# A change to a kernel

A Trainium2 kernel in Tile for eight cores. Each change is traced through the code before it is run; then its result is given, and at the end why.

## The inputs

From the reference program:

~~~python
D_MODEL = 2048
BATCH = 1
SEQ = 256
DEPTH = 1
CHUNK = 64
Q_BLOCK = 128
ATT_HEADS = 4
ATT_HEAD_DIM = 128
ATT_V_DIM = 2 * ATT_HEAD_DIM
ATT_WIDTH = ATT_HEADS * ATT_V_DIM
ROPE_THETA = 10000.0
CONV_CH = D_MODEL - ATT_WIDTH
CONV_WIDTH = 31
QK_COLS = ATT_HEADS * 2 * ATT_HEAD_DIM
IN_COLS = 2 * QK_COLS + ATT_WIDTH + 2 * CONV_CH
MIX_WIDTH = ATT_WIDTH + CONV_CH
FFN_HIDDEN = int(math.ceil(8 * D_MODEL / 3 / 256) * 256)
EPS = 1e-6
LN_EPS = 1e-5
kernel_name = "hybrid_diffattn_conformerconv_block"
_drawn_inputs = setup_float32
def setup_float32(seed: int = 0) -> dict:
    key = jax.random.key(0)
    ks = jax.random.split(key, 20)
    f32 = jnp.float32
    L = DEPTH
    d = ATT_HEAD_DIM
    nrm = lambda k, shape, s: jax.random.normal(k, shape, f32) * s
    return {
        "x": jax.random.normal(ks[0], (BATCH, SEQ, D_MODEL), f32),
        "norm1_g": 1.0 + nrm(ks[1], (L, D_MODEL), 0.02),
        "w_in": nrm(ks[2], (L, D_MODEL, IN_COLS), D_MODEL ** -0.5),
        "q_norm_g": 1.0 + nrm(ks[3], (L, d), 0.02),
        "k_norm_g": 1.0 + nrm(ks[4], (L, d), 0.02),
        "lambda_q1": nrm(ks[5], (L, d), 0.1),
        "lambda_k1": nrm(ks[6], (L, d), 0.1),
        "lambda_q2": nrm(ks[7], (L, d), 0.1),
        "lambda_k2": nrm(ks[8], (L, d), 0.1),
        "subln_g": 1.0 + nrm(ks[9], (L, ATT_V_DIM), 0.02),
        "conv_w": nrm(ks[10], (L, CONV_WIDTH, 1, CONV_CH), CONV_WIDTH ** -0.5),
        "conv_b": nrm(ks[11], (L, CONV_CH), 0.02),
        "conv_ln_g": 1.0 + nrm(ks[12], (L, CONV_CH), 0.02),
        "conv_ln_b": nrm(ks[13], (L, CONV_CH), 0.02),
        "w_out": nrm(ks[14], (L, MIX_WIDTH, D_MODEL), MIX_WIDTH ** -0.5),
        "norm2_g": 1.0 + nrm(ks[15], (L, D_MODEL), 0.02),
        "w_gate": nrm(ks[16], (L, D_MODEL, FFN_HIDDEN), D_MODEL ** -0.5),
        "w_up": nrm(ks[17], (L, D_MODEL, FFN_HIDDEN), D_MODEL ** -0.5),
        "w_down": nrm(ks[18], (L, FFN_HIDDEN, D_MODEL), FFN_HIDDEN ** -0.5),
    }
def setup_float32(seed=0):
    import zlib
    import numpy as np
    out = dict(_drawn_inputs(seed))
    spreads = {}
    factors = {'norm1_g': 2.857,
     'q_norm_g': 5.88,
     'k_norm_g': 5.66,
     'lambda_k2': 3.823,
     'subln_g': 5.333,
     'conv_b': 3.369,
     'conv_ln_g': 6.362,
     'conv_ln_b': 7.004,
     'norm2_g': 4.373}
    for name, (base, spread) in spreads.items():
        noise = np.random.default_rng([zlib.crc32(name.encode()), seed]).standard_normal(out[name].shape)
        drawn = base * np.exp(spread * noise) if base else spread * noise
        out[name] = __import__('jax').numpy.asarray(drawn.astype(out[name].dtype))
    for name, factor in factors.items():
        out[name] = (out[name] * factor).astype(out[name].dtype)
    return out
def setup_inputs():
    return {k: jnp.asarray(v).astype(jnp.bfloat16) for k, v in setup_float32(0).items()}
~~~

## The kernel

This version passes the check below.

~~~python
import numpy as np
import concourse.bass as bass
from concourse import mybir
BF = mybir.dt.bfloat16
F32 = mybir.dt.float32
ALU = mybir.AluOpType
ACTF = mybir.ActivationFunctionType
AX = mybir.AxisListType
S8 = ("core_a", "core_b", "hbm")
NT = 31
EPS = 1e-6
LN_EPS = 1e-5
def input_shard_spec():
    return {
        "conv_w": (None, None, None, S8),
        "conv_b": (None, S8),
        "conv_ln_g": (None, S8),
        "conv_ln_b": (None, S8),
        "w_out": (None, None, S8),
        "norm2_g": (None, S8),
        "w_gate": (None, None, S8),
        "w_up": (None, None, S8),
        "w_down": (None, S8, None),
    }
def _tables():
    d = 128
    inv = 10000.0 ** (-np.arange(0, d, 2, dtype=np.float32) / d)
    ang = np.arange(256, dtype=np.float32)[:, None] * inv[None, :].astype(np.float32)
    cos, sin = np.cos(ang), np.sin(ang)
    cs = np.concatenate([cos, sin], axis=1).astype(np.float32)
    eye = np.eye(128, dtype=np.float32)
    fold = np.concatenate([np.eye(64), np.eye(64)], axis=0).astype(np.float32)
    ab = np.zeros((128, 2), np.float32)
    ab[:64, 0] = 1.0
    ab[64:, 1] = -1.0
    f16 = np.zeros((128, 160), np.float32)
    f16[np.arange(128), 32 + np.arange(128) % 16] = 1.0
    blob = np.concatenate([eye, fold, ab], axis=1).astype(np.float32)
    mask = np.zeros((2, 128, 64), np.float32)
    mask[0, 0, :] = -1e30
    return cs, blob, mask.reshape(256, 64), eye, f16
def kernel(tc, ins, outs):
    nc = tc.nc
    cs_np, blob_np, mask_np, eye_np, f16_np = _tables()
    cs_d = nc.inline_tensor(cs_np, name="cs_tab")
    blob_d = nc.inline_tensor(blob_np, name="blob_tab")
    mask_d = nc.inline_tensor(mask_np, name="mask_tab")
    eye_d = nc.inline_tensor(eye_np, name="eye_tab")
    f16_d = nc.inline_tensor(f16_np, name="f16_tab")
    with (
        tc.sbuf_pool(name="sb", bufs=1) as sb,
        tc.sbuf_pool(name="wk", bufs=2) as wk,
        tc.psum_pool(name="ps", bufs=2) as ps,
    ):
        _body(tc, nc, ins, outs, sb, wk, ps, cs_d, blob_d, mask_d, eye_d, f16_d)
def _body(tc, nc, ins, outs, sb, wk, ps, cs_d, blob_d, mask_d, eye_d, f16_d):
    A = nc.scalar
    V = nc.vector
    G = nc.gpsimd
    T = nc.tensor
    x = ins["x"]
    ET = mybir.EngineType
    def pj(shape, dt=F32):
        return ps.tile(shape, dt, tag="pj", bufs=3, name="pj")
    def sm(shape, dt=F32):
        return ps.tile(shape, dt, tag="sm", bufs=3, name="sm")
    def tp(shape, dt=F32):
        return ps.tile(shape, dt, tag="tp", bufs=2, name="tp")
    def after(inst, other):
        tc.add_manual_dep(
            inst.ins,
            other.ins.name,
            mybir.DependencyInfo(mybir.DependencyClass.Sync, mybir.DependencyReason.DATA),
            reason="pace",
        )
    CH = [(h, c * 512, 512) for h in range(2) for c in range(4)][:-1] + [(1, 1536, 256), (1, 1792, 256)]
    lnR = [sb.tile([8, 256], F32, name=f"lnR{h}") for h in range(2)]
    rU = [sb.tile([128, 8, 128], BF, name=f"rU{h}") for h in range(2)]
    rA = [sb.tile([128, 8, 2, 64], BF, name=f"rA{h}") for h in range(2)]
    hgR = [sb.tile([128, 8, 2, 128], BF, name=f"hgR{h}") for h in range(2)]
    h2R = [sb.tile([8, 128], F32, name=f"h2R{h}") for h in range(2)]
    hres = sb.tile([48, 8, 256], F32, name="hres")
    eR = [sb.tile([128, n], BF, name=f"eR{i}") for i, (_, _, n) in enumerate(CH)]
    oR = [sb.tile([128, n], BF, name=f"oR{i}") for i, (_, _, n) in enumerate(CH)]
    recv = lnR + rU + rA + hgR + h2R + [hres] + eR + oR
    A.preload_act_table_set("natural_log_exp_and_others")
    pid = nc.sync.partition_id()
    par = pid % 2
    hd = pid // 2
    pidv = V.partition_id()
    parv = pidv % 2
    with tc.collective(
        replica_groups=[list(range(8))], shared_outs=[r[:] for r in recv], sems=len(recv) + 1
    ) as cc, tc.manual_schedule():
        sems = list(cc.sems)
        si = [0]
        def send(dst, src, **pat):
            s = sems[si[0]]
            si[0] += 1
            inc = cc.remote_dma_broadcast_einops(dst, src, remote_sem=s, **pat)
            cc.wait_inc(s, inc, acquire=[dst])
        def allgather(dst, src, pat):
            send(dst[:], src, repeat=pat)
        identb = sb.tile([128, 128], BF, name="identb")
        G.memset(identb[:], 0.0)
        G.affine_select(
            out=identb[:], in_=identb[:], compare_op=ALU.not_equal, fill=1.0, base=0, pattern=[[-1, 128]], channel_multiplier=1
        )
        onesb = sb.tile([128, 128], BF, name="onesb")
        onesf = sb.tile([128, 128], F32, name="onesf")
        V.memset(onesb[:], 1.0)
        V.memset(onesf[:], 1.0)
        onesm = sb.tile([8, 128], F32, name="onesm")
        V.memset(onesm[:], 1.0 / 1024)
        uT = sb.tile([128, 286], BF, name="uT")
        V.memset(uT[:, 0:30], 0.0)
        qTp = sb.tile([128, 2, 2, 128], F32, name="qTp")
        V.memset(qTp[:], 0.0)
        epsc = sb.tile([128, 2], F32, name="epsc")
        V.memset(epsc[:, 0:1], EPS)
        V.memset(epsc[:, 1:2], LN_EPS)
        e6 = epsc[:, 0:1]
        e5 = epsc[:, 1:2]
        act = sb.tile([128, 6, 256], BF, name="act")
        V.memset(act[64:128, 5, :], 0.0)
        w_in = ins["w_in"]
        xr = [sb.tile([128, 2048], BF, name=f"xr{h}", tag="x4", bufs=2) for h in range(2)]
        vt1 = sb.tile([16, 128], BF, name="vt1")
        vtA = sb.tile([34, 128], BF, name="vtA")
        vtB = sb.tile([8, 128], BF, name="vtB")
        blob = sb.tile([128, 194], F32, name="blob")
        f16 = sb.tile([128, 160], F32, name="f16")
        gqb = sb.tile([128, 128], BF, name="gqb")
        gkb = sb.tile([128, 128], BF, name="gkb")
        csk = sb.tile([128, 2, 128], F32, name="csk")
        csq = sb.tile([128, 128], F32, name="csq")
        sel = sb.tile([128, 64], F32, name="sel")
        maskf = sb.tile([128, 64], F32, name="maskf")
        xs = sb.tile([128, 2, 256], BF, name="xs")
        def wslice(k0, k1, off, n):
            return w_in[0, k0 * 128 : k1 * 128, bass.ds(off, n)].rearrange("(k p) n -> p k n", p=128)
        def w8(nm):
            return sb.tile([128, 16, 256], BF, name=nm, tag="w8", bufs=4)
        wgg = w8("wgg")
        wk_ = w8("wk_")
        wq = w8("wq")
        wv = w8("wv")
        def load_w(wt, off):
            r = []
            for kh in range(2):
                r.append(
                    nc.sync.dma_start(
                        out=wt[:, kh * 8 : kh * 8 + 8, :], in_=wslice(kh * 8, kh * 8 + 8, hd * 256 + off, 256)
                    )
                )
            return r
        sd = nc.sync.dma_start
        sd(out=vt1[:], in_=ins["norm1_g"][0, :].rearrange("(a b) -> a b", b=128))
        for hf in range(2):
            for c in range(2):
                sd(
                    out=xr[hf][:, c * 1024 : (c + 1) * 1024],
                    in_=x[0, hf * 128 : (hf + 1) * 128, c * 1024 : (c + 1) * 1024],
                )
        G.dma_start(out=vtA[0:31, :], in_=ins["conv_w"][0, :, 0, :])
        G.dma_start(out=vtA[31:32, :], in_=ins["conv_b"][:, :])
        G.dma_start(out=vtA[32:33, :], in_=ins["conv_ln_g"][:, :])
        G.dma_start(out=vtA[33:34, :], in_=ins["conv_ln_b"][:, :])
        for i, n in enumerate(("lambda_q1", "lambda_q2", "lambda_k1", "lambda_k2")):
            G.dma_start(out=vtB[4 + i : 5 + i, :], in_=ins[n][:, :])
        for kh in range(2):
            for g in range(2):
                sd(
                    out=wgg[:, kh * 8 : kh * 8 + 8, g * 128 : g * 128 + 128],
                    in_=wslice(kh * 8, kh * 8 + 8, pid * 128 + (3072 + 1024 * g), 128),
                )
        A.dma_start(out=gkb[:], in_=ins["k_norm_g"][0, :].partition_broadcast(128))
        A.dma_start(out=csk[:], in_=cs_d[:, :].rearrange("(h p) c -> p h c", p=128))
        A.dma_start(out=vtB[0:2, :], in_=ins["norm2_g"][0, :].rearrange("(a b) -> a b", b=128))
        A.dma_start(out=vtB[2:4, :], in_=ins["subln_g"][0, :].rearrange("(a b) -> a b", b=128))
        load_w(wk_, 1024)
        sd(out=blob[:], in_=blob_d[:, :])
        for q in range(2):
            sd(out=csq[q * 64 : q * 64 + 64, :], in_=cs_d[bass.ds(par * 64 + 128 * q, 64), :])
        sd(out=gqb[:], in_=ins["q_norm_g"][0, :].partition_broadcast(128))
        load_w(wq, 0)
        sd(out=sel[:], in_=eye_d[:, bass.ds(par * 64, 64)])
        sd(out=maskf[:], in_=mask_d[bass.ds(par * 128, 128), :])
        paced = load_w(wv, 2048)
        sd(out=f16[:], in_=f16_d[:, :])
        sd(out=xs[:], in_=x[0, :, bass.ds(pid * 256, 256)].rearrange("(h p) n -> p h n", p=128))
        def pace(i):
            if len(paced) >= 4:
                after(i, paced[-4])
            paced.append(i)
        wo = sb.tile([128, 16, 256], BF, name="wo")
        for q in (2, 3, 0, 1):
            pace(
                nc.sync.dma_start(
                    out=wo[:, q * 4 : q * 4 + 4, :],
                    in_=ins["w_out"][0, q * 512 : q * 512 + 512, :].rearrange("(k p) n -> p k n", p=128),
                )
            )
        xh = sb.tile([128, 16, 256], BF, name="xh", tag="x8", bufs=2)
        xl = sb.tile([128, 16, 256], BF, name="xl", tag="x8", bufs=2)
        wgu = {}
        GC = (0, 256, 448)
        def load_gu(gi):
            c0 = GC[gi]
            for g, n in enumerate(("w_gate", "w_up")):
                t = sb.tile([128, 16, 256], BF, name=f"wgu{gi}{g}", **({"tag": "x8", "bufs": 2} if gi == 2 else {}))
                for q in range(4):
                    pace(
                        nc.sync.dma_start(
                            out=t[:, q * 4 : q * 4 + 4, :],
                            in_=ins[n][0, q * 512 : q * 512 + 512, c0 : c0 + 256].rearrange("(k p) n -> p k n", p=128),
                        )
                    )
                wgu[gi, g] = t
        wd = []
        wd2 = [None]
        def load_wd(js):
            for j in js:
                m = 64 if j == 5 else 128
                if j % 2 == 0:
                    wd2[0] = sb.tile([128, 2, 2048], BF, name=f"wd{j}", tag="w8", bufs=4)
                t = wd2[0][:, j % 2, :]
                for c in range(2):
                    pace(
                        nc.sync.dma_start(
                            out=t[0:m, c * 1024 : c * 1024 + 1024],
                            in_=ins["w_down"][0, j * 128 : j * 128 + m, c * 1024 : c * 1024 + 1024],
                        )
                    )
                wd.append(t)
        load_gu(0)
        load_gu(1)
        identf = blob[:, 0:128]
        foldJ = blob[:, 128:192]
        g1p = sm([128, 16], BF)
        T.transpose(g1p[:], vt1[:], identb[0:16, 0:16])
        g1 = sb.tile([128, 16], F32, name="g1")
        V.tensor_copy(g1[:], g1p[:])
        ms1 = sb.tile([128, 2], F32, name="ms1")
        rs1 = sb.tile([128, 2], F32, name="rs1")
        epk = sb.tile([128, 2], F32, name="epk")
        def rows_of(hf):
            return slice(hf * 128, hf * 128 + 128)
        def xt_chunk(hf, c):
            rows = rows_of(hf)
            kb = slice(c * 4, c * 4 + 4)
            p = tp([128, 4, 128], BF)
            for i in range(4):
                T.transpose(p[:, i, :], xr[hf][:, (c * 4 + i) * 128 : (c * 4 + i + 1) * 128], identb[:])
            t = wk.tile([128, 4, 128], F32, name="xt", tag="xt", bufs=5)
            V.tensor_tensor(t[:], p[:], g1[:, kb].unsqueeze(2).to_broadcast([128, 4, 128]), op=ALU.mult)
            A.activation(xh[:, kb, rows], t[:], ACTF.Copy)
            return lambda e: e.tensor_tensor(xl[:, kb, rows], t[:], xh[:, kb, rows], op=ALU.subtract)
        def msq(hf):
            junk = sb.tile([128, 2048], BF, name="junk", tag="m5", bufs=1)
            A.activation(junk[:], xr[hf][:], ACTF.Square, accum_out=ms1[:, hf : hf + 1])
            lns = wk.tile([128, 1], F32, name="lns", tag="lns")
            A.activation(lns[:], ms1[:, hf : hf + 1], ACTF.Ln, bias=e6, scale=1.0 / 2048)
            A.activation(rs1[:, hf : hf + 1], lns[:], ACTF.Exp, scale=-0.5)
        bg = []
        def fill(us):
            while bg and us > 0:
                try:
                    us -= next(bg[0])
                except StopIteration:
                    bg.pop(0)
        def drain(g):
            for _ in g:
                pass
        Ck = sb.tile([128, 2, 128], F32, name="Ck")
        Sk = sb.tile([128, 2, 128], F32, name="Sk")
        Cq = sb.tile([128, 128], F32, name="Cq")
        Sq = sb.tile([128, 128], F32, name="Sq")
        kT = sb.tile([128, 2, 256], F32, name="kT")
        vv = [sb.tile([128, 256], BF, name=f"vv{h}") for h in range(2)]
        pg = {}
        def g_gagg(hf):
            p = pj([128, 256])
            pg[hf] = p
            for kb in range(16):
                T.matmul(p[:], lhsT=xh[:, kb, rows_of(hf)], rhs=wgg[:, kb, :], start=kb == 0, stop=kb == 15)
                yield 0.134
        def normrope(p, ep, C, S):
            ss = wk.tile([128, 2], F32, name="ss", tag="ss")
            jk = wk.tile([128, 128], BF, name="jk", tag="jk")
            for c in range(2):
                A.activation(jk[:], p[:, c * 128 : c * 128 + 128], ACTF.Square, accum_out=ss[:, c : c + 1])
            rs = wk.tile([128, 2], F32, name="rsx", tag="rsx")
            A.activation(rs[:], ss[:], ACTF.Ln, bias=ep, scale=1.0 / 128)
            A.activation(rs[:], rs[:], ACTF.Exp, scale=-0.5)
            pv = p[:].rearrange("p (c d) -> p c d", c=2)
            t1 = wk.tile([128, 2, 128], F32, name="t1", tag="t1")
            t2 = wk.tile([128, 2, 128], F32, name="t2", tag="t2")
            V.tensor_tensor(t1[:], pv, C.unsqueeze(1).to_broadcast([128, 2, 128]), op=ALU.mult)
            V.tensor_tensor(t2[:, :, 0:64], pv[:, :, 64:128], S[:, 0:64].unsqueeze(1).to_broadcast([128, 2, 64]), op=ALU.mult)
            V.tensor_tensor(t2[:, :, 64:128], pv[:, :, 0:64], S[:, 64:128].unsqueeze(1).to_broadcast([128, 2, 64]), op=ALU.mult)
            V.tensor_tensor(t1[:], t1[:], t2[:], op=ALU.add)
            V.tensor_tensor(t1[:], t1[:], rs[:].unsqueeze(2).to_broadcast([128, 2, 128]), op=ALU.mult)
            return t1
        tr = {}
        def g_k(hf):
            p = pj([128, 256])
            for i in range(32):
                kb = i % 16
                xx = xh[:, kb, rows_of(hf)] if i < 16 else xl[:, kb, rows_of(hf)]
                T.matmul(p[:], lhsT=xx, rhs=wk_[:, kb, :], start=i == 0, stop=i == 31)
                yield 0.134
            tr["k", hf] = normrope(p, epk[:, hf : hf + 1], Ck[:, hf, :], Sk[:, hf, :])
        def k_T(hf):
            pt = sm([128, 2, 128])
            for c in range(2):
                T.transpose(pt[:, c, :], tr["k", hf][:, c, :], identf)
            V.tensor_copy(kT[:, :, rows_of(hf)], pt[:])
        def g_q():
            p = pj([128, 256])
            for i in range(32):
                kb = i % 16
                xx = xqh[:, kb, :] if i < 16 else xql[:, kb, :]
                T.matmul(p[:], lhsT=xx, rhs=wq[:, kb, :], start=i == 0, stop=i == 31)
                yield 0.134
            tr["q"] = normrope(p, epq[:], Cq[:], Sq[:])
        def q_T():
            pt = sm([128, 2, 128])
            for c in range(2):
                T.transpose(pt[:, c, :], tr["q"][:, c, :], identf)
            for c in range(2):
                V.tensor_copy(qTp[:, c, :, c * 64 : c * 64 + 64], pt[:, c, :].rearrange("p (h q) -> p h q", h=2))
        def g_v(hf):
            p = pj([128, 256])
            for kb in range(16):
                T.matmul(p[:], lhsT=xh[:, kb, rows_of(hf)], rhs=wv[:, kb, :], start=kb == 0, stop=kb == 15)
                yield 0.134
            A.activation(vv[hf][:], p[:], ACTF.Copy, scale=rs1[:, hf : hf + 1])
        us_ = {}
        def sig(dst, z):
            A.activation(dst, z, ACTF.Exp, scale=-1.0)
            A.activation(dst, dst, ACTF.Ln, bias=1.0)
            A.activation(dst, dst, ACTF.Exp, scale=-1.0)
        def u_gate(hf):
            z = wk.tile([128, 128], F32, name="z", tag="ta")
            V.tensor_scalar(z[:], pg[hf][:, 128:256], rs1[:, hf : hf + 1], -80.0, op0=ALU.mult, op1=ALU.max)
            e = wk.tile([128, 128], F32, name="ez", tag="ge")
            sig(e[:], z[:])
            u = wk.tile([128, 128], BF, name="u", tag="u")
            V.scalar_tensor_tensor(u[:], pg[hf][:, 0:128], rs1[:, hf : hf + 1], e[:], op0=ALU.mult, op1=ALU.mult)
            us_[hf] = u
        def u_T(hf):
            pt = sm([128, 128], BF)
            T.transpose(pt[:], us_[hf][:], identb[:])
            A.activation(uT[:, 30 + hf * 128 : 158 + hf * 128], pt[:], ACTF.Copy)
        yst_ = {}
        def g_conv(hf):
            py = tp([128, 128])
            for t in range(NT):
                T.matmul(
                    py[:], lhsT=dg[:, t, :], rhs=uT[:, hf * 128 + t : hf * 128 + t + 128], start=t == 0, stop=t == NT - 1
                )
                yield 0.066
            yst = wk.tile([128, 2, 128], F32, name="yst", tag="yst")
            A.activation(yst[:, 0, :], py[:], ACTF.Identity, bias=cbc)
            A.activation(yst[:, 1, :], py[:], ACTF.Square, bias=cbc)
            yst_[hf] = yst
        def conv_stat(hf):
            pst = sm([128, 256])
            T.matmul(pst[:], lhsT=onesf[:], rhs=yst_[hf][:].rearrange("p a b -> p (a b)"), start=True, stop=True)
            st = wk.tile([1, 256], F32, name="st", tag="t2")
            V.tensor_copy(st[:], pst[0:1, :])
            allgather(lnR[hf], st[:], "R p f -> S (R p) f")
        ln_ = {}
        def ln_a(hf):
            pt = sm([128, 256])
            T.matmul(pt[:], lhsT=onesm[0:8, :], rhs=lnR[hf][:], start=True, stop=True)
            m2 = wk.tile([128, 128], F32, name="lnm2", tag="lnm2")
            A.activation(m2[:], pt[:, 0:128], ACTF.Square)
            yc = wk.tile([128, 128], F32, name="yc", tag="yc")
            V.tensor_tensor(yc[:], yst_[hf][:, 0, :], pt[:, 0:128], op=ALU.subtract)
            var = wk.tile([128, 128], F32, name="lnv", tag="lnv")
            V.tensor_tensor(var[:], pt[:, 128:256], m2[:], op=ALU.subtract)
            V.tensor_scalar(var[:], var[:], 0.0, None, op0=ALU.max)
            A.activation(var[:], var[:], ACTF.Ln, bias=e5)
            A.activation(var[:], var[:], ACTF.Exp, scale=-0.5)
            ln_[hf] = (yc, var)
        def ln_b(hf):
            yc, var = ln_[hf]
            V.scalar_tensor_tensor(yc[:], yc[:], lngc, var[:], op0=ALU.mult, op1=ALU.mult)
            V.tensor_scalar(yc[:], yc[:], lnbc, -80.0, op0=ALU.add, op1=ALU.max)
            e = wk.tile([128, 128], F32, name="lne", tag="lne")
            sig(e[:], yc[:])
            us = wk.tile([128, 128], BF, name="us", tag="us")
            V.tensor_tensor(us[:], yc[:], e[:], op=ALU.mult)
            allgather(rU[hf], us[:], "R p f -> S p R f")
        at_ = {}
        def att_S(hf):
            kN = hf * 128 + 128
            s = sm([128, 256])
            for c in range(2):
                T.matmul(s[:, 0:kN], lhsT=qTp[:, c, hf, :], rhs=kT[:, c, 0:kN], start=c == 0, stop=False)
            T.matmul(s[:, kN - 64 : kN], lhsT=onesb[:], rhs=maskb[:], start=False, stop=True)
            mx = wk.tile([128, 1], F32, name="mx", tag="mx")
            V.reduce_max(mx[:], s[:, 0:kN], axis=AX.X, negate=True)
            e = wk.tile([128, 256], BF, name="e", tag="e")
            l = wk.tile([128, 1], F32, name="l", tag="l")
            A.activation(e[:, 0:kN], s[:, 0:kN], ACTF.Exp, bias=mx[:], accum_out=l[:])
            V.reciprocal(l[:], l[:])
            jr = wk.tile([128, 64], BF, name="jr", tag="jr")
            V.tensor_scalar(jr[:], foldJ, l[:], coef[:], op0=ALU.mult, op1=ALU.mult)
            at_[hf] = (e, jr)
        def att_P(hf):
            e, jr = at_[hf]
            nb = hf + 1
            pw = sm([128, 2, 64])
            for b in range(nb):
                T.matmul(pw[:, b, :], lhsT=e[:, b * 128 : b * 128 + 128], rhs=jr[:], start=True, stop=True)
            wT = wk.tile([128, 2, 64], BF, name="wT", tag="wT")
            V.tensor_copy(wT[:, 0:nb, :], pw[:, 0:nb, :])
            at_[hf] = wT
        def att_V(hf):
            wT = at_[hf]
            nb = hf + 1
            pa = sm([128, 2, 64])
            for eb in range(2):
                for b in range(nb):
                    T.matmul(
                        pa[:, eb, :], lhsT=vv[b][:, eb * 128 : eb * 128 + 128], rhs=wT[:, b, :], start=b == 0, stop=b == nb - 1
                    )
            sq = wk.tile([128, 2, 64], BF, name="sqa", tag="sqa")
            A.activation(sq[:], pa[:], ACTF.Square)
            at_[hf] = (pa, sq)
        def att_N(hf):
            pa, sq = at_[hf]
            pss = sm([128, 64])
            for eb in range(2):
                T.matmul(pss[:], lhsT=onesb[:], rhs=sq[:, eb, :], start=eb == 0, stop=eb == 1)
            ra = wk.tile([128, 64], F32, name="ra", tag="ra")
            A.activation(ra[:], pss[:], ACTF.Ln, bias=e6, scale=1.0 / 256)
            A.activation(ra[:], ra[:], ACTF.Exp, scale=-0.5)
            at = wk.tile([128, 2, 64], BF, name="at", tag="at")
            for eb in range(2):
                V.scalar_tensor_tensor(
                    at[:, eb, :], pa[:, eb, :], subg[:, eb : eb + 1], ra[:], op0=ALU.mult, op1=ALU.mult
                )
            allgather(rA[hf], at[:], "R p e q -> S p R e q")
        hs = sb.tile([128, 2, 256], F32, name="hs")
        rs2 = sb.tile([128, 256], F32, name="rs2")
        sq2_ = {}
        def c_stage(hf):
            hg = wk.tile([128, 2, 128], BF, name="hg", tag="hg")
            for cb in range(2):
                cols = slice(cb * 128, cb * 128 + 128)
                pc = pj([128, 128])
                T.matmul(pc[:], lhsT=xs[:, hf, cols], rhs=identb[:], start=True, stop=False)
                for h in range(4):
                    for eb in range(2):
                        T.matmul(
                            pc[:].rearrange("p (i q) -> p i q", i=2),
                            lhsT=wo[:, h * 2 + eb, cols],
                            rhs=rA[hf][:, 2 * h : 2 * h + 2, eb, :],
                            start=False,
                            stop=False,
                        )
                for r in range(8):
                    T.matmul(pc[:], lhsT=wo[:, 8 + r, cols], rhs=rU[hf][:, r, :], start=False, stop=r == 7)
                A.activation(hg[:, cb, :], pc[:], ACTF.Copy, scale=g2c[:, cb : cb + 1])
                V.tensor_copy(hs[:, cb, rows_of(hf)], pc[:])
            allgather(hgR[hf], hg[:], "R p c q -> S p R c q")
            sq = wk.tile([128, 2, 128], BF, name="sqh", tag="sqh")
            A.activation(sq[:], hs[:, :, rows_of(hf)], ACTF.Square)
            sq2_[hf] = sq
        def c_stat(hf):
            p2 = sm([128, 128])
            for cb in range(2):
                T.matmul(p2[:], lhsT=onesb[:], rhs=sq2_[hf][:, cb, :], start=cb == 0, stop=cb == 1)
            st = wk.tile([1, 128], F32, name="st2", tag="st2")
            V.tensor_copy(st[:], p2[0:1, :])
            allgather(h2R[hf], st[:], "R p f -> S (R p) f")
        def c_res(hf):
            ph = sm([128, 256])
            for cb in range(2):
                T.transpose(ph[:, cb * 128 : cb * 128 + 128], hs[:, cb, rows_of(hf)], identf)
            hT = wk.tile([128, 256], F32, name="hT", tag="t1")
            V.tensor_copy(hT[:], ph[:])
            send(hres[hf * 32 : hf * 32 + 16], hT[:], rearrange="R (S a) f -> S a R f")
        def rs2_stage(hf):
            p3 = sm([128, 128])
            T.matmul(p3[:], lhsT=onesf[0:8, :], rhs=h2R[hf][:], start=True, stop=True)
            lt = wk.tile([128, 128], F32, name="lt", tag="lt")
            A.activation(lt[:], p3[:], ACTF.Ln, bias=e6, scale=1.0 / 2048)
            A.activation(rs2[:, rows_of(hf)], lt[:], ACTF.Exp, scale=-0.5)
        def glu(dst, pgate, pup, rsg, rsu, m):
            ta = wk.tile([128, 128], F32, name="ta", tag="ta")
            V.tensor_tensor(ta[0:m], pgate, rsg, op=ALU.mult)
            tb = wk.tile([128, 128], F32, name="tb", tag="tb")
            V.tensor_tensor(tb[0:m], pup, rsu, op=ALU.mult)
            V.tensor_scalar(ta[0:m], ta[0:m], -80.0, None, op0=ALU.max)
            e = wk.tile([128, 128], F32, name="ge", tag="ge")
            sig(e[0:m], ta[0:m])
            V.tensor_tensor(tb[0:m], tb[0:m], ta[0:m], op=ALU.mult)
            V.tensor_tensor(dst, tb[0:m], e[0:m], op=ALU.mult)
        dp_ = {}
        def g_d(j, hf):
            p = pj([128, 2, 128])
            dp_[j, hf] = p
            for g in range(1 if j == 5 else 2):
                for kb in range(16):
                    if j == 5:
                        w = m5[:, kb, :]
                    else:
                        o = j * 128 - GC[j // 2]
                        w = wgu[j // 2, g][:, kb, o : o + 128]
                    T.matmul(p[:, g, :], lhsT=w, rhs=hgR[hf][:, kb // 2, kb % 2, :], start=kb == 0, stop=kb == 15)
                    yield 0.066
        def d_glu(j, hf):
            rw = rows_of(hf)
            p = dp_[j, hf]
            if j == 5:
                glu(act[0:64, 5, rw], p[0:64, 0, :], p[64:128, 0, :], rs2[0:64, rw], rs2[64:128, rw], 64)
            else:
                glu(act[:, j, rw], p[:, 0, :], p[:, 1, :], rs2[:, rw], rs2[:, rw], 128)
        def d_block(j, hf):
            drain(g_d(j, hf))
            d_glu(j, hf)
        def e_chunk(i):
            hf, c0, n = CH[i]
            po = pj([128, 512])
            for j in range(6):
                T.matmul(po[:, 0:n], lhsT=act[:, j, rows_of(hf)], rhs=wd[j][:, c0 : c0 + n], start=j == 0, stop=j == 5)
            ep = wk.tile([128, 512], BF, name="ep", tag="t2")
            V.tensor_copy(ep[:, 0 : n // 2], po[:, 0 : n // 2])
            A.activation(ep[:, n // 2 : n], po[:, n // 2 : n], ACTF.Copy)
            send(eR[i][:], ep[:, 0:n], rearrange="R (S a) f -> S (R a) f")
        def e_fold(i):
            hf, c0, n = CH[i]
            b = hf * 32
            pf = sm([128, 512])
            T.matmul(pf[:, 0:n], lhsT=fW[:, 32 - b : 160 - b], rhs=eR[i][:], start=True, stop=True)
            ob = wk.tile([48, 512], BF, name="ob", tag="yst")
            V.tensor_tensor(
                ob[b : b + 16, 0:n],
                pf[b : b + 16, 0:n],
                hres[b : b + 16].rearrange("a r f -> a (r f)")[:, c0 : c0 + n],
                op=ALU.add,
            )
            send(oR[i][:], ob[b : b + 16, 0:n], repeat="R a f -> S (R a) f")
            nc.sync.dma_start(out=outs[0][0, hf * 128 : hf * 128 + 128, c0 : c0 + n], in_=oR[i][:])
        def rope_tab(C, S, cs, g, e):
            e.tensor_tensor(C[:, 0:64], cs[:, 0:64], g[:, 0:64], op=ALU.mult)
            e.tensor_tensor(C[:, 64:128], cs[:, 0:64], g[:, 64:128], op=ALU.mult)
            e.tensor_tensor(S[:, 64:128], cs[:, 64:128], g[:, 0:64], op=ALU.mult)
            e.tensor_tensor(S[:, 0:64], cs[:, 64:128], g[:, 64:128], op=ALU.mult)
            e.tensor_scalar(S[:, 0:64], S[:, 0:64], -1.0, 0.0, op0=ALU.mult, op1=ALU.add)
        def diag(e, t):
            if e is A:
                A.activation(dg[:, t, :], identb[:], ACTF.Copy, scale=vc[:, t : t + 1])
            else:
                e.tensor_scalar(dg[:, t, :], identb[:], vc[:, t : t + 1], 0.0, op0=ALU.mult, op1=ALU.add)
        lo = {}
        for c in range(4):
            lo[0, c] = xt_chunk(0, c)
            lo[0, c](G)
        v2p = sm([128, 34], BF)
        T.transpose(v2p[:], vtA[:], identb[0:34, 0:34])
        msq(0)
        vc = sb.tile([128, 42], F32, name="vc")
        dg = sb.tile([128, NT, 128], BF, name="dg")
        for c in range(4):
            lo[1, c] = xt_chunk(1, c)
            if c == 0:
                V.tensor_copy(vc[:, 0:34], v2p[:])
        cbc = vc[:, 31:32]
        lngc = vc[:, 32:33]
        lnbc = vc[:, 33:34]
        g2c = vc[:, 34:36]
        for t in range(17, 31):
            diag(G, t)
        for t in range(0, 14):
            diag(V, t)
        ga, gb = g_gagg(0), g_gagg(1)
        bg.append(ga)
        fill(1.05)
        bg.insert(0, gb)
        fill(1.05)
        bg.pop(0)
        fill(9)
        msq(1)
        u_gate(0)
        for t in range(14, 17):
            diag(A, t)
        bg.append(gb)
        fill(9)
        lo[1, 0](V)
        u_gate(1)
        for c in range(1, 4):
            lo[1, c](V)
        V.tensor_scalar(epk[:], ms1[:], EPS / 2048, EPS * EPS, op0=ALU.mult, op1=ALU.add)
        for hf in range(2):
            rope_tab(Ck[:, hf, :], Sk[:, hf, :], csk[:, hf, :], gkb, G)
        bg.append(g_k(0))
        fill(2.0)
        u_T(0)
        fill(0.8)
        u_T(1)
        xqh = sb.tile([128, 16, 128], BF, name="xqh", tag="x4", bufs=2)
        xql = sb.tile([128, 16, 128], BF, name="xql", tag="x4", bufs=2)
        for hf in range(2):
            V.tensor_copy(xqh[:, :, hf * 64 : hf * 64 + 64], xh[:, :, bass.ds(parv * 64 + 128 * hf, 64)])
            V.tensor_copy(xql[:, :, hf * 64 : hf * 64 + 64], xl[:, :, bass.ds(parv * 64 + 128 * hf, 64)])
        fill(9)
        drain(g_conv(0))
        gqs = sb.tile([128, 128], F32, name="gqs")
        G.tensor_scalar(gqs[:], gqb[:], 128.0**-0.5, 0.0, op0=ALU.mult, op1=ALU.add)
        rope_tab(Cq, Sq, csq, gqs, G)
        maskb = sb.tile([128, 64], BF, name="maskb")
        G.tensor_copy(maskb[:], maskf[:])
        v2q = sm([128, 8], BF)
        T.transpose(v2q[:], vtB[:], identb[0:8, 0:8])
        epq = sb.tile([128, 1], F32, name="epq")
        V.tensor_copy(vc[:, 34:42], v2q[:])
        subg = sb.tile([128, 2], F32, name="subg")
        V.tensor_scalar(subg[:], vc[:, 36:38], 1.0 - (0.8 - 0.6), None, op0=ALU.mult)
        lamp = sb.tile([128, 2], F32, name="lamp")
        V.tensor_tensor(lamp[:], vc[:, 38:40], vc[:, 40:42], op=ALU.mult)
        bg.append(g_q())
        fill(0.9)
        conv_stat(0)
        pe = sm([128, 1])
        for hf in range(2):
            T.matmul(pe[hf * 64 : hf * 64 + 64, :], lhsT=sel[:], rhs=epk[:, hf : hf + 1], start=True, stop=True)
        V.tensor_copy(epq[:], pe[:])
        fill(0.5)
        k_T(0)
        lps = sm([128, 2])
        T.matmul(lps[:], lhsT=onesf[:], rhs=lamp[:], start=True, stop=True)
        lam2 = sb.tile([128, 2], F32, name="lam2")
        A.activation(lam2[:], lps[:], ACTF.Exp)
        coef = sb.tile([128, 1], F32, name="coef")
        lam = sb.tile([128, 1], F32, name="lam")
        V.scalar_tensor_tensor(lam[:], lam2[:, 0:1], 0.8 - 0.6, lam2[:, 1:2], op0=ALU.add, op1=ALU.subtract)
        V.scalar_tensor_tensor(coef[:], lam[:], blob[:, 193:194], blob[:, 192:193], op0=ALU.mult, op1=ALU.add)
        fill(2.0)
        ln_a(0)
        fill(9)
        ln_b(0)
        bg.append(g_v(0))
        fill(9)
        q_T()
        bg.append(g_conv(1))
        fill(0.4)
        att_S(0)
        fill(1.1)
        att_P(0)
        fill(0.25)
        att_V(0)
        fill(0.2)
        att_N(0)
        fill(9)
        bg.append(g_k(1))
        fill(0.8)
        conv_stat(1)
        fill(1.2)
        c_stage(0)
        fill(0.9)
        c_stat(0)
        c_res(0)
        ln_a(1)
        ln_b(1)
        fill(9)
        bg.append(g_v(1))
        fill(9)
        load_wd((0, 1))
        load_gu(2)
        load_wd((2, 3, 4, 5))
        m5 = sb.tile([128, 16, 128], BF, name="m5", tag="m5", bufs=1)
        rs2_stage(0)
        bg.append(g_d(0, 0))
        fill(0.7)
        k_T(1)
        fill(0.5)
        att_S(1)
        fill(9)
        att_P(1)
        d_glu(0, 0)
        bg.append(g_d(1, 0))
        fill(1.0)
        att_V(1)
        fill(0.5)
        att_N(1)
        fill(9)
        d_glu(1, 0)
        fW = sb.tile([128, 160], BF, name="fW")
        G.tensor_copy(fW[:], f16[:])
        d_block(2, 0)
        c_stage(1)
        bg.append(g_d(3, 0))
        fill(1.1)
        c_stat(1)
        c_res(1)
        fill(9)
        d_glu(3, 0)
        for g in range(2):
            G.tensor_copy(m5[:, :, g * 64 : g * 64 + 64], wgu[2, g][:, :, 192:256])
        G.memset(wd[5][64:128, :], 0.0)
        d_block(4, 0)
        d_block(5, 0)
        rs2_stage(1)
        for j in range(6):
            d_block(j, 1)
        n = len(CH)
        for i in range(n):
            e_chunk(i)
            if i >= 2:
                e_fold(i - 2)
        e_fold(n - 2)
        e_fold(n - 1)
~~~

## The check

Each version is built for the chip and then run in the instruction-level simulator with its race detector on. The run must end, and the outputs must be finite and agree with the reference within bounds. A version can fail by a data race, a semaphore race, a deadlock, NaN or inf, wrong values, a read of memory that it has not written, or a refusal by the build. The simulator fills memory that was never written with NaN and refuses most reads of bytes that still belong to an earlier tile. Tile gives a tile its slot at its first write; tiles of one tag take their slots in the order in which the code first writes them, while other ready work may be reordered; a deadlock over slots is found when the kernel is built.

## Change 1, to the kernel above

~~~diff
--- before.py
+++ after.py
@@ -166,26 +166,26 @@
         G.dma_start(out=vtA[31:32, :], in_=ins["conv_b"][:, :])
         G.dma_start(out=vtA[32:33, :], in_=ins["conv_ln_g"][:, :])
         G.dma_start(out=vtA[33:34, :], in_=ins["conv_ln_b"][:, :])
+        load_w(wk_, 1024)
+        A.dma_start(out=gkb[:], in_=ins["k_norm_g"][0, :].partition_broadcast(128))
+        A.dma_start(out=csk[:], in_=cs_d[:, :].rearrange("(h p) c -> p h c", p=128))
+        for q in range(2):
+            sd(out=csq[q * 64 : q * 64 + 64, :], in_=cs_d[bass.ds(par * 64 + 128 * q, 64), :])
+        sd(out=gqb[:], in_=ins["q_norm_g"][0, :].partition_broadcast(128))
+        load_w(wq, 0)
+        sd(out=sel[:], in_=eye_d[:, bass.ds(par * 64, 64)])
+        sd(out=blob[:], in_=blob_d[:, :])
+        sd(out=maskf[:], in_=mask_d[bass.ds(par * 128, 128), :])
         for i, n in enumerate(("lambda_q1", "lambda_q2", "lambda_k1", "lambda_k2")):
-            G.dma_start(out=vtB[4 + i : 5 + i, :], in_=ins[n][:, :])
+            sd(out=vtB[4 + i : 5 + i, :], in_=ins[n][:, :])
         for kh in range(2):
             for g in range(2):
                 sd(
                     out=wgg[:, kh * 8 : kh * 8 + 8, g * 128 : g * 128 + 128],
                     in_=wslice(kh * 8, kh * 8 + 8, pid * 128 + (3072 + 1024 * g), 128),
                 )
-        A.dma_start(out=gkb[:], in_=ins["k_norm_g"][0, :].partition_broadcast(128))
-        A.dma_start(out=csk[:], in_=cs_d[:, :].rearrange("(h p) c -> p h c", p=128))
-        A.dma_start(out=vtB[0:2, :], in_=ins["norm2_g"][0, :].rearrange("(a b) -> a b", b=128))
-        A.dma_start(out=vtB[2:4, :], in_=ins["subln_g"][0, :].rearrange("(a b) -> a b", b=128))
-        load_w(wk_, 1024)
-        sd(out=blob[:], in_=blob_d[:, :])
-        for q in range(2):
-            sd(out=csq[q * 64 : q * 64 + 64, :], in_=cs_d[bass.ds(par * 64 + 128 * q, 64), :])
-        sd(out=gqb[:], in_=ins["q_norm_g"][0, :].partition_broadcast(128))
-        load_w(wq, 0)
-        sd(out=sel[:], in_=eye_d[:, bass.ds(par * 64, 64)])
-        sd(out=maskf[:], in_=mask_d[bass.ds(par * 128, 128), :])
+        sd(out=vtB[0:2, :], in_=ins["norm2_g"][0, :].rearrange("(a b) -> a b", b=128))
+        sd(out=vtB[2:4, :], in_=ins["subln_g"][0, :].rearrange("(a b) -> a b", b=128))
         paced = load_w(wv, 2048)
         sd(out=f16[:], in_=f16_d[:, :])
         sd(out=xs[:], in_=x[0, :, bass.ds(pid * 256, 256)].rearrange("(h p) n -> p h n", p=128))
@@ -208,7 +208,7 @@
         def load_gu(gi):
             c0 = GC[gi]
             for g, n in enumerate(("w_gate", "w_up")):
-                t = sb.tile([128, 16, 256], BF, name=f"wgu{gi}{g}", **({"tag": "x8", "bufs": 2} if gi == 2 else {}))
+                t = sb.tile([128, 16, 256], BF, name=f"wgu{gi}{g}", **({"tag": ("g1", "x8")[gi - 1], "bufs": 2} if gi else {}))
                 for q in range(4):
                     pace(
                         nc.sync.dma_start(
@@ -234,7 +234,6 @@
                     )
                 wd.append(t)
         load_gu(0)
-        load_gu(1)
         identf = blob[:, 0:128]
         foldJ = blob[:, 128:192]
         g1p = sm([128, 16], BF)
@@ -256,9 +255,10 @@
             V.tensor_tensor(t[:], p[:], g1[:, kb].unsqueeze(2).to_broadcast([128, 4, 128]), op=ALU.mult)
             A.activation(xh[:, kb, rows], t[:], ACTF.Copy)
             return lambda e: e.tensor_tensor(xl[:, kb, rows], t[:], xh[:, kb, rows], op=ALU.subtract)
+        dg = sb.tile([128, NT, 128], BF, name="dg")
         def msq(hf):
-            junk = sb.tile([128, 2048], BF, name="junk", tag="m5", bufs=1)
-            A.activation(junk[:], xr[hf][:], ACTF.Square, accum_out=ms1[:, hf : hf + 1])
+            junk = dg[:, 0:16, :].rearrange("p a b -> p (a b)")
+            A.activation(junk, xr[hf][:], ACTF.Square, accum_out=ms1[:, hf : hf + 1])
             lns = wk.tile([128, 1], F32, name="lns", tag="lns")
             A.activation(lns[:], ms1[:, hf : hf + 1], ACTF.Ln, bias=e6, scale=1.0 / 2048)
             A.activation(rs1[:, hf : hf + 1], lns[:], ACTF.Exp, scale=-0.5)
@@ -448,7 +448,7 @@
         hs = sb.tile([128, 2, 256], F32, name="hs")
         rs2 = sb.tile([128, 256], F32, name="rs2")
         sq2_ = {}
-        def c_stage(hf):
+        def g_c(hf):
             hg = wk.tile([128, 2, 128], BF, name="hg", tag="hg")
             for cb in range(2):
                 cols = slice(cb * 128, cb * 128 + 128)
@@ -463,8 +463,10 @@
                             start=False,
                             stop=False,
                         )
+                        yield 0.066
                 for r in range(8):
                     T.matmul(pc[:], lhsT=wo[:, 8 + r, cols], rhs=rU[hf][:, r, :], start=False, stop=r == 7)
+                    yield 0.066
                 A.activation(hg[:, cb, :], pc[:], ACTF.Copy, scale=g2c[:, cb : cb + 1])
                 V.tensor_copy(hs[:, cb, rows_of(hf)], pc[:])
             allgather(hgR[hf], hg[:], "R p c q -> S p R c q")
@@ -562,77 +564,69 @@
         for c in range(4):
             lo[0, c] = xt_chunk(0, c)
             lo[0, c](G)
+        lo[1, 0] = xt_chunk(1, 0)
+        lo[1, 1] = xt_chunk(1, 1)
         v2p = sm([128, 34], BF)
         T.transpose(v2p[:], vtA[:], identb[0:34, 0:34])
+        bg.append(g_k(0))
+        fill(0.8)
+        lo[1, 2] = xt_chunk(1, 2)
+        fill(0.4)
+        lo[1, 3] = xt_chunk(1, 3)
         msq(0)
+        for hf in range(2):
+            rope_tab(Ck[:, hf, :], Sk[:, hf, :], csk[:, hf, :], gkb, G)
+        xq = sb.tile([128, 2, 16, 128], BF, name="xq", tag="g1", bufs=2)
+        xqh, xql = xq[:, 0], xq[:, 1]
+        def own_rows(dst, src):
+            for hf in range(2):
+                V.tensor_copy(dst[:, :, hf * 64 : hf * 64 + 64], src[:, :, bass.ds(parv * 64 + 128 * hf, 64)])
+        own_rows(xqh, xh)
+        for c in range(4):
+            lo[1, c](V)
+        V.tensor_scalar(epk[:, 0:1], ms1[:, 0:1], EPS / 2048, EPS * EPS, op0=ALU.mult, op1=ALU.add)
+        own_rows(xql, xl)
         vc = sb.tile([128, 42], F32, name="vc")
-        dg = sb.tile([128, NT, 128], BF, name="dg")
-        for c in range(4):
-            lo[1, c] = xt_chunk(1, c)
-            if c == 0:
-                V.tensor_copy(vc[:, 0:34], v2p[:])
+        V.tensor_copy(vc[:, 0:34], v2p[:])
         cbc = vc[:, 31:32]
         lngc = vc[:, 32:33]
         lnbc = vc[:, 33:34]
         g2c = vc[:, 34:36]
-        for t in range(17, 31):
-            diag(G, t)
-        for t in range(0, 14):
-            diag(V, t)
-        ga, gb = g_gagg(0), g_gagg(1)
-        bg.append(ga)
-        fill(1.05)
-        bg.insert(0, gb)
-        fill(1.05)
-        bg.pop(0)
-        fill(9)
-        msq(1)
-        u_gate(0)
-        for t in range(14, 17):
-            diag(A, t)
-        bg.append(gb)
-        fill(9)
-        lo[1, 0](V)
-        u_gate(1)
-        for c in range(1, 4):
-            lo[1, c](V)
-        V.tensor_scalar(epk[:], ms1[:], EPS / 2048, EPS * EPS, op0=ALU.mult, op1=ALU.add)
-        for hf in range(2):
-            rope_tab(Ck[:, hf, :], Sk[:, hf, :], csk[:, hf, :], gkb, G)
-        bg.append(g_k(0))
-        fill(2.0)
-        u_T(0)
-        fill(0.8)
-        u_T(1)
-        xqh = sb.tile([128, 16, 128], BF, name="xqh", tag="x4", bufs=2)
-        xql = sb.tile([128, 16, 128], BF, name="xql", tag="x4", bufs=2)
-        for hf in range(2):
-            V.tensor_copy(xqh[:, :, hf * 64 : hf * 64 + 64], xh[:, :, bass.ds(parv * 64 + 128 * hf, 64)])
-            V.tensor_copy(xql[:, :, hf * 64 : hf * 64 + 64], xl[:, :, bass.ds(parv * 64 + 128 * hf, 64)])
-        fill(9)
-        drain(g_conv(0))
         gqs = sb.tile([128, 128], F32, name="gqs")
         G.tensor_scalar(gqs[:], gqb[:], 128.0**-0.5, 0.0, op0=ALU.mult, op1=ALU.add)
         rope_tab(Cq, Sq, csq, gqs, G)
+        fill(9)
+        msq(1)
+        V.tensor_scalar(epk[:, 1:2], ms1[:, 1:2], EPS / 2048, EPS * EPS, op0=ALU.mult, op1=ALU.add)
+        bg.append(g_q())
+        fill(2.6)
+        epq = sb.tile([128, 1], F32, name="epq")
+        pe = sm([128, 1])
+        for hf in range(2):
+            T.matmul(pe[hf * 64 : hf * 64 + 64, :], lhsT=sel[:], rhs=epk[:, hf : hf + 1], start=True, stop=True)
+        V.tensor_copy(epq[:], pe[:])
         maskb = sb.tile([128, 64], BF, name="maskb")
         G.tensor_copy(maskb[:], maskf[:])
+        for t in range(16, 31):
+            diag(G, t)
+        fill(9)
+        bg.append(g_k(1))
+        fill(0.9)
+        k_T(0)
+        fill(1.4)
+        q_T()
+        for t in range(0, 13):
+            diag(V, t)
+        for t in range(13, 16):
+            diag(A, t)
         v2q = sm([128, 8], BF)
         T.transpose(v2q[:], vtB[:], identb[0:8, 0:8])
-        epq = sb.tile([128, 1], F32, name="epq")
         V.tensor_copy(vc[:, 34:42], v2q[:])
         subg = sb.tile([128, 2], F32, name="subg")
         V.tensor_scalar(subg[:], vc[:, 36:38], 1.0 - (0.8 - 0.6), None, op0=ALU.mult)
         lamp = sb.tile([128, 2], F32, name="lamp")
         V.tensor_tensor(lamp[:], vc[:, 38:40], vc[:, 40:42], op=ALU.mult)
-        bg.append(g_q())
-        fill(0.9)
-        conv_stat(0)
-        pe = sm([128, 1])
-        for hf in range(2):
-            T.matmul(pe[hf * 64 : hf * 64 + 64, :], lhsT=sel[:], rhs=epk[:, hf : hf + 1], start=True, stop=True)
-        V.tensor_copy(epq[:], pe[:])
         fill(0.5)
-        k_T(0)
         lps = sm([128, 2])
         T.matmul(lps[:], lhsT=onesf[:], rhs=lamp[:], start=True, stop=True)
         lam2 = sb.tile([128, 2], F32, name="lam2")
@@ -641,70 +635,77 @@
         lam = sb.tile([128, 1], F32, name="lam")
         V.scalar_tensor_tensor(lam[:], lam2[:, 0:1], 0.8 - 0.6, lam2[:, 1:2], op0=ALU.add, op1=ALU.subtract)
         V.scalar_tensor_tensor(coef[:], lam[:], blob[:, 193:194], blob[:, 192:193], op0=ALU.mult, op1=ALU.add)
-        fill(2.0)
+        att_S(0)
+        bg.insert(0, g_gagg(0))
+        fill(1.2)
+        att_P(0)
+        fill(0.95)
+        u_gate(0)
+        fill(9)
+        bg.append(g_v(0))
+        fill(0.4)
+        u_T(0)
+        fill(0.4)
+        load_gu(1)
+        drain(g_conv(0))
+        fill(0.8)
+        conv_stat(0)
+        fill(9)
+        att_V(0)
+        bg.append(g_gagg(1))
+        fill(0.3)
+        att_N(0)
+        fill(0.3)
+        k_T(1)
+        fill(0.3)
         ln_a(0)
         fill(9)
         ln_b(0)
-        bg.append(g_v(0))
-        fill(9)
-        q_T()
+        u_gate(1)
+        att_S(1)
+        bg.append(g_v(1))
+        fill(1.3)
+        att_P(1)
+        fill(9)
+        load_gu(2)
+        load_wd((0, 1, 2, 3, 4, 5))
+        m5 = sb.tile([128, 16, 128], BF, name="m5", tag="x4", bufs=2)
+        att_V(1)
+        u_T(1)
+        drain(g_c(0))
         bg.append(g_conv(1))
-        fill(0.4)
-        att_S(0)
-        fill(1.1)
-        att_P(0)
-        fill(0.25)
-        att_V(0)
-        fill(0.2)
-        att_N(0)
-        fill(9)
-        bg.append(g_k(1))
-        fill(0.8)
-        conv_stat(1)
-        fill(1.2)
-        c_stage(0)
-        fill(0.9)
+        fill(0.3)
+        att_N(1)
+        fill(0.6)
         c_stat(0)
         c_res(0)
-        ln_a(1)
-        ln_b(1)
-        fill(9)
-        bg.append(g_v(1))
-        fill(9)
-        load_wd((0, 1))
-        load_gu(2)
-        load_wd((2, 3, 4, 5))
-        m5 = sb.tile([128, 16, 128], BF, name="m5", tag="m5", bufs=1)
-        rs2_stage(0)
+        fill(9)
         bg.append(g_d(0, 0))
         fill(0.7)
-        k_T(1)
-        fill(0.5)
-        att_S(1)
-        fill(9)
-        att_P(1)
+        conv_stat(1)
+        rs2_stage(0)
+        fill(9)
         d_glu(0, 0)
         bg.append(g_d(1, 0))
         fill(1.0)
-        att_V(1)
-        fill(0.5)
-        att_N(1)
-        fill(9)
+        ln_a(1)
+        fill(9)
+        ln_b(1)
         d_glu(1, 0)
         fW = sb.tile([128, 160], BF, name="fW")
         G.tensor_copy(fW[:], f16[:])
         d_block(2, 0)
-        c_stage(1)
-        bg.append(g_d(3, 0))
+        d_block(3, 0)
+        drain(g_c(1))
+        for g in range(2):
+            G.tensor_copy(m5[:, :, g * 64 : g * 64 + 64], wgu[2, g][:, :, 192:256])
+        G.memset(wd[5][64:128, :], 0.0)
+        bg.append(g_d(4, 0))
         fill(1.1)
         c_stat(1)
         c_res(1)
         fill(9)
-        d_glu(3, 0)
-        for g in range(2):
-            G.tensor_copy(m5[:, :, g * 64 : g * 64 + 64], wgu[2, g][:, :, 192:256])
-        G.memset(wd[5][64:128, :], 0.0)
-        d_block(4, 0)
+        d_glu(4, 0)
         d_block(5, 0)
         rs2_stage(1)
         for j in range(6):
~~~

### Trace

1. Hunks in diff order.
 - Load order: `wk_`, `csq`, `gqb`, `wq`, `sel`, `blob`, `maskf` go ahead of `wgg`. The `vtB` loads move to the sync queue.
 - `load_gu`: gi=1 gets tag "g1" with bufs 2, and gi=2 keeps "x8". `load_gu(1)` leaves its early place.
 - `dg` is created earlier, and `msq` writes its junk into `dg[:, 0:16, :]`. The old junk tile (tag "m5") goes.
 - `c_stage` becomes the generator `g_c`, with yields between matmuls.
 - The main sequence is rewritten: `xq` (tag "g1"), split `epk`, diag ranges 16-30 / 0-12 / 13-15, `g_k` and `g_q` first, `g_gagg` and conv later, attention earlier, `m5` in tag "x4".

2. Load order. Do the reordered loads still write every byte under the same names? `vtB` gets rows 0:2, 2:4 and 4..7, which is 8 rows, before `T.transpose(v2q[:], vtB[:], identb[0:8, 0:8])`. Every other moved load keeps its destination. Tag w8 (4 slots) is now first written as wk_, wq, wgg, wv. `load_wd` makes three pairs (wd0, wd2, wd4), which need three releases. By that call `g_k(1)`, `g_q` and `g_gagg(1)` have been drained by `fill(9)`, so every old reader precedes the reuse.

3. Tag g1. The tiles are `xq` [128,2,16,128] BF = 2·16·128·2 = 8192 B, and wgu10 and wgu11 at 16·256·2 = 8192 B each. With two slots, `xq` is written first by `own_rows`, wgu10 takes another slot, and wgu11 needs an old one. `load_gu(1)` comes after the `fill(9)` that ends `g_q` (20 matmuls in `fill(2.6)`, 12 after it), so the last read of `xq` does not depend on these loads.
 Does another tile carry that tag? `g1 = sb.tile([128, 16], F32, name="g1")` names no tag. A default tag equal to the name puts it in the same group, and its call states no bufs while the pool has bufs=1.
 Sharing two slots, the order is g1, xq, wgu10, wgu11: wgu10 takes g1's slot, whose last read is the multiply in `xt_chunk(1, 3)`, and wgu11 takes xq's. Both are finished earlier in program order, so two slots suffice even with the collision.
 One slot would make wgu11 wait for wgu10, whose readers also need wgu11 in `g_d(2, 0)`, which is a deadlock. Which count holds when one call omits bufs is not shown in the printed lines. The later calls ask for 2 explicitly. This stays a risk, not a finding.

4. Space. Junk's 4096 B "m5" slot disappears, since m5 (16·128·2 = 4096 B) fits x4 (2048·2 = 4096 B). xq lives in slots the two wgu tiles need anyway. Nothing grows.

5. Junk in `dg`. Can it destroy diagonals? `msq(0)` and `msq(1)` write t = 0..15. `diag` writes 16..30 on GpSimd, and 0..12 (VectorE) and 13..15 (ScalarE) after `msq(1)`. The WAW on 0..12 crosses engines through one tile, which Tile tracks. 15 + 13 + 3 = 31 columns are all written before `drain(g_conv(0))`. `vc[:, 0:34]` is copied before the first diag.

6. First `g_k(0)` fills. 0.8 gives 6 matmuls and 0.4 gives 3, so normrope is not reached. `xh` rows 0-127 are written for all 16 kb. `xl` rows 0-127 come from `lo[0, c](G)`, emitted earlier. The ending `fill(9)` has 23·0.134 = 3.08 left, so normrope is emitted there, after `rope_tab(Ck...)` and `epk[:, 0:1]`. The missing half, `epk[:, 1:2]`, is written before `pe` reads both columns, and `epq` is written before `g_q` ends. That order holds.

7. `own_rows`. `xqh, xql = xq[:, 0], xq[:, 1]` gives [128,16,128] views. `own_rows(xqh, xh)` follows all eight xh writes. `own_rows(xql, xl)` follows `lo[1, c](V)` and the GpSimd halves. The xt tag has 5 slots, and the eighth tile needs the third's slot, freed by `lo[0, 2](G)`. Nothing circular appears.

8. Does `u_gate(0)` read a complete `pg[0]`? `bg.insert(0, g_gagg(0))` puts it first. `fill(1.2)`: after 8 matmuls 0.128 is left, so a ninth runs. `fill(0.95)`: seven more use 0.938, 0.012 remains, the generator ends, and one `g_k(1)` matmul follows. 9 + 7 = 16, complete by a small margin.

9. PSUM slots.
 - pj (3): the worst overlap is g_k(1)'s tile with pg[0], two live. Later g_v(0), pg[1], g_v(1) and g_c's `pc` come one or two at a time.
 - sm (3): v2p lives to the vc copy with no other sm tile between. `pa` of att_V(1) spans u_T(1)'s `pt` and then `pss`, three at most, and pt is read at once.
 - tp (2): xt chunks, then one conv tile at a time.
 Interleaved accumulation groups lie in separate tags, hence separate banks. The Trainium skill's PSUM page says a `first_mm` clears the bits of a whole bank's written quadrants, so separate banks keep `g_k` partial sums safe from `xt_chunk` and `g_gagg`.

10. Attention and conv inputs.
 - att_S(0): q_T, k_T(0), maskb and coef all precede.
 - att_V(0): g_v(0) is ended by the `fill(9)` before it.
 - att_S(1): k_T(1) comes after g_k(1) ended.
 - att_V(1): g_v(1) is drained.
 - g_conv(0) reads columns 0..157, which are the zeros and u_T(0). g_conv(1) reads 128..285, after u_T(1).
 - g_c(0) needs rA[0], rU[0] and g2c, which exist. g_c(1) needs att_N(1) and ln_b(1), both earlier.

11. wk tags. t1 holds the k0 and q results, and k1's comes after k_T(0) and q_T, so two are live. hT follows k_T(1). yst[0] is last read by ln_a(0), before yst[1].

12. Sends. Each takes the next semaphore in call order, the order is the same on eight cores, and the count is unchanged (`c_res` twice, hence the +1). Each receive buffer keeps its own wait. Sends trail their producers in program order, so no cross-core cycle follows.

13. Tail. m5 takes an xr slot after both msq calls. It is filled from wgu[2,g] before `d_block(5, 0)`. `G.memset(wd[5][64:128, :], 0.0)` stays ahead of `e_chunk`. `d_glu(j, 0)` follows `rs2_stage(0)`. x8 is reloaded after g_v(1), the last reader of xh.

14. Weighing. No printed line gives a race, an unwritten read or a cycle. The riskiest new access is the load of wgu11 over xq under tag "g1", a tag the small g1 tile may share. It closes with `bufs: 2`, because g1's last read is in `xt_chunk(1, 3)` and xq's is in `g_q`, both before `load_gu(1)`. The remaining doubt is how two bufs values on one tag are met. The forecast is a pass.

Verdict before the run: it passes the check (chance of passing: 66 in 100).

### Result

The version was refused by the build.

~~~text
AssertionError: In a pool, same tags must have the same bufs, align_bytes and offset, but bufs 2 != 1 or align_bytes 32 != 32 or offset None != None for g1
~~~

## Trying a fix

Step 3 found this collision and left open how the build treats it. The message settles it: in tag g1 the call `name="g1"` brings bufs 1 and `xq` and the gi=1 weights ask for 2. The small tile needs a tag of its own, in one line.

~~~diff
--- before.py
+++ after.py
@@ -239,5 +239,5 @@
         g1p = sm([128, 16], BF)
         T.transpose(g1p[:], vt1[:], identb[0:16, 0:16])
-        g1 = sb.tile([128, 16], F32, name="g1")
+        g1 = sb.tile([128, 16], F32, name="g1", tag="g1c")
         V.tensor_copy(g1[:], g1p[:])
         ms1 = sb.tile([128, 2], F32, name="ms1")
~~~

Tag g1 then holds only `xq`, wgu10 and wgu11, all with bufs 2 and 8192 bytes each; g1c is used nowhere else. The small tile keeps the separate 64-byte slot it had before the change, and the 4096-byte m5 slot is gone, so space should fit. wgu11 waits for the last `g_q` read, which precedes it. The remaining risk is a fault in the rewritten sequence that the refusal hid. Chance of passing: 84 in 100.

The patched version passed the check.

The run confirms that one tag name was the fault and that the rewritten sequence hid no second fault that the check finds; the patched version was not run on a chip. The patch cures the fault: the small `g1` tile leaves the group of large ones. It gives up no part of the change and adds no wait. Renaming the tag of `xq` and of the gi=1 weights instead would also separate them.

## Why change 1 failed

Within a pool, tiles of one tag must have the same `bufs`, `align_bytes` and `offset`; this rule stands in the build's message, and here only `bufs` differs. A call without a tag falls under its own name, and one without `bufs` takes the pool's 1. Before the change no other tile in `sb` carried the small norm tile's name as a tag, so its default count met no other.

On a chip. The build refuses this version, so no program exists and nothing reaches a chip.

The trace in hindsight. Step 3 went wrong. It found the shared tag and the two counts, then worked out slot orders for two slots and for one, instead of treating the disagreement itself as the failure.

The printed code gave good reason to doubt that: where a tag's tiles in `sb` are created at several calls, each call repeats the same count, as with "x4", "x8" and "w8". Step 14 lowered this to a remaining doubt about two counts on one tag and forecast a pass.

Step 11 holds for "t1" and "yst" but does not trace tag "t2", which `normrope` shares with `st` and `ep`; that changes nothing here. Step 9 gives a false reason when it says that interleaved accumulation groups lie in separate tags: `g_k(1)` and `g_gagg(0)` interleave, and both take their tile from `pj`. They hold different slots of that tag, and PSUM slots are padded to a bank, so its conclusion stands. The patched version passed with both orders as the change wrote them.

To carry over. When a change introduces a tag name, search the same pool for every other tile under that tag, whether by an explicit `tag` or by its name used as its default tag; if the calls differ in `bufs`, the pool's default included, or in `align_bytes` or `offset`, expect the build to refuse the kernel.
